# A change to a kernel

A Trainium2 kernel in raw Bass. Each change is traced through the code before it is run; then its result is given, and at the end why.

## The inputs

From the reference program:

~~~python
D_MODEL = 1024
BATCH = 1
SEQ = 1024
DEPTH = 2
DEC_BATCH = 8
DEC_SEQ = 4
PAST_LEN = 8192
PAGE_SIZE = 128
N_EVEN = (DEPTH + 1) // 2
N_ODD = DEPTH // 2
H_A = 4
DK_A = 128
DV_A = 128
CONV_W = 4
CHUNK_A = 64
G_B = 4
DG_B = 128
CHUNK_B = 128
H_C = 4
DK_C = 128
DV_C = 256
CHUNK_C = 64
D_FF = 4 * D_MODEL
EPS = 1e-6
QK_A = H_A * DK_A
V_A = H_A * DV_A
CONV_CH = 2 * QK_A + V_A
W_B = G_B * DG_B
D_IN_EVEN = CONV_CH + V_A + 2 * H_A + 2 * W_B
D_MIX_EVEN = V_A + W_B
QK_C = H_C * DK_C
V_C = H_C * DV_C
D_IN_ODD = 2 * QK_C + V_C + 2 * H_C + V_C
kernel_name = 'hybrid_gdn_sgu_mlstm_step'
~~~

The reference program's inputs, by name, type and shape:

~~~text
x_prompt: float32 [1, 1024, 1024]
x_sample: float32 [8, 4, 1024]
state_gdn: float32 [1, 8, 4, 128, 128]
state_gdn_conv: float32 [1, 8, 3, 1536]
state_mlstm_c: float32 [1, 8, 4, 128, 256]
state_mlstm_n: float32 [1, 8, 4, 128]
state_mlstm_m: float32 [1, 8, 4]
norm_g: float32 [2, 4, 1024]
w_in_even: float32 [1, 1024, 3080]
conv_w: float32 [1, 4, 1536]
a_log: float32 [1, 4]
dt_bias: float32 [1, 4]
gdn_norm_g: float32 [1, 128]
sgu_norm_g: float32 [1, 4, 128]
sgu_w: float32 [1, 4, 128, 128]
sgu_b: float32 [1, 4, 128]
w_out_even: float32 [1, 1024, 1024]
w_in_odd: float32 [1, 1024, 3080]
gate_b_odd: float32 [1, 8]
mlstm_norm_g: float32 [1, 256]
w_out_odd: float32 [1, 1024, 1024]
w_ff1: float32 [2, 1024, 4096]
w_ff2: float32 [2, 4096, 1024]
~~~

## The kernel

This version passes the check below. Parts that the changes do not touch are left out, as marked.

~~~python
from contextlib import ExitStack
import concourse.bass as bass
from concourse import mybir
F32 = mybir.dt.float32
F32R = mybir.dt.float32r
ALU = mybir.AluOpType
ACT = mybir.ActivationFunctionType
P = 128
D = 1024
KT = D // P
NP = 1024
NB, LS = 8, 4
NS = NB * LS
T = NP + NS
TILES = NP // P
H = 4
DFF = 4 * D
CONVW = 4
NCONV = 12
NCH = 24
# ... lines 21 to 28 left out
FK = 4
# ... lines 30 to 37 stand in the diff
         ("post", 0, 1, 3, "A"), ("pre", 1, 1, 0, "A"), ("post", 1, 0, 1, "B"), ("pre", 1, 0, 2, "B"),
         ("post", 1, 1, 1, "B"), ("pre", 1, 1, 2, "B"), ("post", 1, 0, 3, "A"), ("post", 1, 1, 3, "B")]
PRE = [e for e, n in enumerate(NORMS) if n[0] == "pre"]
# ... lines 41 to 51 left out
class Plan:
    def __init__(self):
        self.units, self.order, self.jobs = [], [], {}
        self.schedule()
        self.count()
    def unit(self, kind, l, g, a, k=0):
        u = len(self.units)
        self.units.append((kind, l, g, a, k))
        rows = [[("d", u, p)] for p in range(PIECES[g])]
        if kind == "out" and OUT_NORM[l, g] in (2, 12):
            rows[-1].append(("sq", OUT_NORM[l, g], a))
        if kind == "f2" and a == FG - 1:
            per = KT // PIECES[g]
            ends = {0: 6, 1: 7} if k == 0 else {0: 3, 1: 7}
# ... lines 66 to 76 stand in the diff
        rows = []
        for f in range(f0, f1):
            for k in range(FK):
                rows += self.unit("f1", l, g, f, k)
            for k in range(FK):
                rows += self.unit("f2", l, g, f, k)
        return rows
    def mix(self, rows, side):
        done = 0
        for i, row in enumerate(rows):
            self.order += row
            upto = (i + 1) * len(side) // len(rows)
            self.order += side[done:upto]
            done = upto
        self.order += side[done:]
    def norm(self, e, squares=True):
        kind = NORMS[e][0]
        out = [("sq", e, c) for c in range(KT)] if squares else []
        out.append(("on", e))
        nxt = e + 1 if kind == "post" and e < 14 else None
        for c in range(KT):
            out.append(("ap" if kind == "post" else "pr", e, c))
            if nxt is not None and c:
                out.append(("sq", nxt, c - 1))
        if nxt is not None:
            out.append(("sq", nxt, KT - 1))
            out += self.norm(nxt, False)
        return out
    @staticmethod
    def gdn(tiles):
        out = []
        for i, t in enumerate(tiles):
            if i == 0:
                out += [("gx", t), ("gx2", t), ("g", t, "act", 0), ("g", t, "sum", 0)]
            out += [("g", t, s, 0) for s in ("dec", "kk", "kT", "l0")]
            more = i + 1 < len(tiles)
            if more:
                out.append(("gx", t + 1))
            for q in range(1, LEVELS):
                out += [("g", t, "la", q), ("g", t, "lb", q)]
                if q == 2:
                    out.append(("g", t, "gact", 0))
                if q == 4 and more:
                    out.append(("g", t + 1, "act", 0))
            out += [("g", t, s, 0) for s in ("zw", "vn", "o")]
            if more:
                out.append(("g", t + 1, "sum", 0))
            out.append(("g", t, "oT", 0))
            if more:
                out.append(("gx2", t + 1))
        return out
    @staticmethod
    def gdn_sample():
        t = TILES
        out = [("gx", t), ("gx2", t)] + [("g", t, s, 0) for s in ("act", "sum", "dec", "kk", "kT", "l0")]
        out += [("g", t, "la", 1), ("g", t, "lb", 1), ("g", t, "gact", 0), ("g", t, "zw", 0)]
        for j in range(2):
            out += [("gs", "vn", j), ("gs", "o", j), ("gs", "u", 2 * j), ("gs", "u", 2 * j + 1)]
        out += [("gs", "end", 0), ("g", t, "oT", 0)]
        return out
    @staticmethod
    def ml(tiles):
        out = []
        for t in tiles:
            out += [("mx", t), ("rest",), ("rest",)]
            if t < TILES:
                out += [("m", t, s) for s in ("mA", "mB", "mC", "mD", "mE", "mF")]
            else:
                out += [("m", t, s) for s in ("mA", "mB", "mC")]
                for h in range(H):
                    out += [("ms", "num", h, 0), ("ms", "dc", h, 0), ("ms", "dc", h, 1)]
                out += [("ms", "end", 0, 0), ("m", t, "mF")]
# ... lines 149 to 180 stand in the diff
        evac = {"act_evac": 0, "dve_evac": 0}
        begun, self.ends = set(), {}
        for item in self.order:
# ... lines 184 to 199 left out
            for key in keys:
# ... lines 201 to 203 left out
                if wide and slot % 2:
                    slot = (slot + 1) % 4
# ... lines 206 to 210 left out
                slot = (slot + len(banks)) % 4
            for o in ended:
                key = (item[1], o) if item[0] == "d" else o
                rank += 1
# ... lines 215 to 224 stand in the diff
def build(nc, x_prompt, x_sample, state_gdn, state_gdn_conv, state_mlstm_c, state_mlstm_n, state_mlstm_m,
# ... lines 226 to 229 left out
    with ctx:
        sems = {}
        def S(name):
            if name not in sems:
                sems[name] = ctx.enter_context(nc.semaphore(name))
            return sems[name]
# ... lines 236 to 243 left out
        arena = sb("arena", [P, 12608])
        relu2 = sb("relu2", [P, 2, GN[1]])
# ... lines 246 to 251 left out
        ones = sb("ones", [P, P])
# ... lines 253 to 263 left out
        par = sb("par", [P, P])
# ... lines 265 to 268 left out
        cols = sb("cols", [P, TILES + 1, 6, H])
# ... lines 270 to 278 left out
        epsc = sb("epsc", [P, 1])
# ... lines 280 to 282 left out
        h1hi = nc.alloc_sbuf_tensor_at("h1hi", [P, FK, GN[1]], F32R, offset=ff_at)
        h1lo = nc.alloc_sbuf_tensor_at("h1lo", [P, FK, GN[1]], F32R, offset=ff_at + 4 * FK * GN[1])
        def carve(region, *shapes, at=0):
            out = []
            for shape in shapes:
                size = 1
                for s in shape:
                    size *= s
                v = region[:, at:at + size]
                if len(shape) > 1:
                    names = "abcd"[:len(shape)]
                    v = v.rearrange("p (" + " ".join(names) + ") -> p " + " ".join(names),
                                    **dict(zip(names, shape)))
                out.append(v)
                at += size
            assert at <= region.shape[1], at
            return out
        xc2, pout2, sgw_in, tails, csT, before3, tail_tm = carve(
            ffh, (2, XR), (2, GN[1]), (H, P), (NCONV, 27), (NCONV, 24), (NCONV, 3), (512,))
        def ACC(name, g):
# ... lines 303 to 309 stand in the diff
        def gdn_map(t):
            n = P if t < TILES else NS
            keys = ["X", "QH", "SQ", "RB", "DT", "QD", "XX", "RW", "KD", "RU", "VB"]
# ... lines 313 to 339 left out
        def M4(i):
            return MB[:, i, :].rearrange("p (h n) -> p h n", h=4)
        def out_of(key, g):
            b = PLAN.jobs[key]["bank"]
            return DB[:, b:b + 2, 0:272] if g else DB[:, b, 0:512]
        def like(v, g):
            return v[:, 0:GN[1]].rearrange("p (a n) -> p a n", a=2) if g else v[:, 0:GN[0]]
        def tok(t):
            g = 0 if t < 4 else 1
            n = P if t < TILES else NS
            c0 = t * P - G0[g]
            return g, slice(c0, c0 + n), n
# ... lines 352 to 364 left out
        def evac_wait(eng, key):
            sem, v = PLAN.jobs[key]["read"]
            eng.wait_ge(S(sem), v)
# ... lines 368 to 375 stand in the diff
                    src = w_ff2[l][a * FK * P:(a + 1) * FK * P, 2 * k * P:2 * (k + 1) * P]
# ... lines 377 to 383 left out
                if u >= 2:
# ... lines 385 to 390 stand in the diff
                return pe.matmul(out, lhsT, rhs, start=start, stop=stop)
            def begin(key):
                for other in PLAN.jobs[key]["before"]:
                    evac_wait(pe, other)
# ... lines 395 to 398 left out
            def inputs_ready(kind, l, g, t):
                if kind == "in":
                    e = {(0, 0): 0, (0, 1): 1, (1, 0): 5, (1, 1): 9}[l, g]
                    pe.wait_ge(S("h_split"), KT * PRE.index(e) + t + 1)
                elif kind == "f1":
                    e = {(0, 0): 3, (0, 1): 7, (1, 0): 11, (1, 1): 13}[l, g]
                    pe.wait_ge(S("h_split"), KT * PRE.index(e) + t + 1)
# ... lines 406 to 437 left out
                        last.then_inc(S("job_done"), 1)
# ... lines 439 to 447 stand in the diff
                for k in range(KT):
                    last = pe.transpose(MB[:, b + k // 4, (k % 4) * P:(k % 4) * P + n],
                                        x_tm[0:n, slot, k * P:(k + 1) * P], ident[0:n, 0:n])
                last.then_inc(S("x_turned"), 1)
            def misc(name):
# ... lines 453 to 469 left out
                else:
                    q = int(name[-1])
                    pe.wait_ge(S("conv_done"), 2 * NCONV)
# ... lines 473 to 487 left out
            def gate(l, g):
# ... lines 489 to 492 left out
                for i, t in enumerate(range(*GT[g])):
                    _, c, n = tok(t)
                    for k in range(KT):
                        for q, (x, w) in enumerate(((hhi, wg_hi), (hlo, wg_hi), (hhi, wg_lo))):
                            last = mm(DB[0:n, b, i * 8:(i + 1) * 8], x[g][:, k, c], w[:, k, :],
                                      start=k == 0 and q == 0, stop=k == KT - 1 and q == 2)
# ... lines 499 to 505 stand in the diff
                        pe.wait_ge(S("x_cpA"), TILES + 1)
# ... lines 507 to 514 left out
                    if g:
                        smp = cols[0:NS, TILES, 5, :]
                        mm(MB[0:NS, 0, 32:36], triUS[:, :], smp)
# ... lines 518 to 524 stand in the diff
                        b, c = (1, j * P) if t < TILES else (2, 0)
                        last = pe.transpose(MB[0:H, b, c:c + n], cols[0:n, t, 0, :], ident[0:n, 0:n])
                    last.then_inc(S("gc_rows"), 1)
            def gdn(t, step, q):
# ... lines 529 to 533 left out
                w = lambda name, v=t + 1: pe.wait_ge(S("g_" + name), v)
# ... lines 535 to 545 stand in the diff
                        w("on", t)
# ... lines 547 to 573 left out
                elif step == "l0":
# ... lines 575 to 581 stand in the diff
                elif step == "la":
# ... lines 583 to 586 left out
                        s(last, "t2")
# ... lines 588 to 593 stand in the diff
                            if q < lv - 1:
# ... lines 595 to 634 left out
            def gdn_sample(step, j):
# ... lines 636 to 655 left out
                elif step == "u":
# ... lines 657 to 662 left out
                    for q in range(2):
# ... lines 664 to 670 stand in the diff
                        for part in range(2):
# ... lines 672 to 678 stand in the diff
                        for q, r in enumerate((AR, LWR, MR)):
# ... lines 680 to 687 left out
            def ml(t, step):
# ... lines 689 to 692 left out
                s = lambda ins, name: ins.then_inc(S("g_" + name), 1)
# ... lines 694 to 803 left out
        def _(act):
            A_ = act.activation
            steps_done = [0]
            def own(ins):
                steps_done[0] += 1
                ins.then_inc(S("act_step"), 1)
                return steps_done[0]
            def after(k):
                act.wait_ge(S("act_step"), k)
            def hi(u):
# ... lines 814 to 818 left out
                A_(whi[:, u % 2, :], wst[:, u % 2, :], ACT.Copy).then_inc(S("w_hi"), 1)
            def done(key):
                act.wait_ge(S("job_done"), PLAN.jobs[key]["done"])
            def in_end(u, l, g, c):
                i = PLAN.in_rank[u]
                b, n = i % 2, GN[g]
                if l == 0 and c < NCONV:
# ... lines 826 to 833 stand in the diff
                        A_(row[:, 3:275], DB[:, bank, 0:272], ACT.Copy)
                        A_(row[:, 275:515], DB[:, bank + 1, 0:240], ACT.Copy)
# ... lines 836 to 838 left out
                else:
                    if l == 0:
                        func = (ACT.Silu if c < 16 else ACT.Gelu) if g == 0 else ACT.Copy
                    else:
                        func = ACT.Copy if c < 16 else ACT.Sigmoid
                    if i >= 2:
# ... lines 845 to 853 stand in the diff
                if kind == "in":
                    in_end(u, l, g, a)
                elif kind == "out":
# ... lines 857 to 866 left out
                    A_(like(ACC(name, g)[:, a, :], g), out_of(key, g), ACT.Copy).then_inc(S("act_evac"), 1)
                elif kind == "f1":
                    f = PLAN.ff1_rank[u]
                    if a == 0 and k == 0:
                        count = {(0, 0): 48, (0, 1): 72, (1, 0): 96, (1, 1): 96}[l, g]
                        for b in range(2):
                            act.wait_ge(S(f"stored{b}"), 16 * (count // 2))
# ... lines 874 to 877 left out
# ... lines 878 to 884 stand in the diff
                A_(ACC("AB"[g], g)[:, 4:8, c], M4(2 * (t % 2) + 1)[:, :, 0:n], ACT.Copy).then_inc(S("x_cpB"), 1)
            def misc(name):
# ... lines 887 to 891 left out
                if name == "par":
                    A_(par[:, :], DB[:, b, 0:P], ACT.Copy).then_inc(S("act_evac"), 1)
                elif name == "csT":
                    A_(csT.rearrange("p a b -> p (a b)"), DB[:, b, 0:NCONV * 24], ACT.Copy).then_inc(S("act_evac"), 1)
                else:
# ... lines 897 to 899 left out
                    A_(tail_tm[0:27], DB[0:27, b, :], ACT.Copy).then_inc(S("act_evac"), 1)
            def square(e, c):
# ... lines 902 to 906 left out
                if kind == "pre":
                    if e < 2:
                        act.wait_ge(S("x_cpA" if c < 4 else "x_cpB"), GT[g][1])
                    else:
                        act.wait_ge(S("x_new"), KT * POST.index(e - 1) + c + 1)
# ... lines 912 to 932 left out
            def gate(l, g):
# ... lines 934 to 947 left out
            def softplus(name, z, v):
# ... lines 949 to 951 left out
                A_(gtmp[:, 1, :], gtmp[:, 2, :], ACT.Ln, bias=1.0).then_inc(S(name), 1)
            def gdn_prep(g, i):
                sl = slice(*GT[g])
                t0 = GT[g][0]
                if i == 0:
                    evac_wait(act, ("gate", 0, g))
                    A_(cols[:, sl, 1, :], gates[:, sl, 0:4], ACT.Sigmoid).then_inc(S("gexp"), 1)
                    if g == 0:
                        act.wait_ge(S("hvec_loaded"), 16 * 3)
                        A_(hvec[:, 2, :], hvec[:, 0, :], ACT.Exp).then_inc(S("gexp"), 1)
                    softplus("g_softplus", "z_ready", g)
                elif i == 1:
                    act.wait_ge(S("gc_ready"), 2 * g + 1)
                    A_(cols[:, sl, 2, :], cols[:, sl, 0, :], ACT.Exp).then_inc(S("gexp"), 1)
                    act.wait_ge(S("gc_ready"), 2 * g + 2)
                    A_(cols[:, sl, 3, :], cols[:, sl, 3, :], ACT.Exp)
                    last = A_(cols[:, t0:t0 + 4, 4, :], MB[:, 0, 36:52].rearrange("p (t h) -> p t h", h=H), ACT.Exp)
# ... lines 969 to 975 stand in the diff
                        last = A_(GR[0:H, 512:544], MB[0:H, 2, 0:NS], ACT.Copy)
                    last.then_inc(S("gr_rows"), 1)
            def gdn(t, step, q):
# ... lines 979 to 982 left out
                s = lambda ins, name: ins.then_inc(S("g_" + name), 1)
# ... lines 984 to 993 left out
                elif step == "gact" and g:
                    w("xgate", 16 * (t + 1))
# ... lines 996 to 1005 stand in the diff
# ... lines 1006 to 1020 left out
                elif step == "kT":
# ... lines 1022 to 1028 stand in the diff
                elif step == "zw":
# ... lines 1030 to 1041 left out
            def out_squares(t):
# ... lines 1043 to 1049 left out
                A_(small[0:n, 5, :], small[0:n, 4, :], ACT.Exp, scale=-0.5).then_inc(S("g_ossr"), 1)
            def gdn_sample(step, j):
                m = gdn_map(TILES)
                if step == "vn":
                    act.wait_ge(S("g_vnew"), TILES + 1 + j)
                    A_(m["VN"][0:NS, 2 * j:2 * j + 2], M4(1)[0:NS, 2 * j:2 * j + 2], ACT.Copy)\
                        .then_inc(S("g_vns"), 1)
                elif step == "end":
                    act.wait_ge(S("g_ofb"), TILES + 1)
                    A_(hhi[1][:, 4:8, tok(TILES)[1]], m["X"][:, 16:20], ACT.Copy).then_inc(S("g_hib"), 1)
                    out_squares(TILES)
            def ml_prep(g, i):
                if i == 0:
                    softplus("g_softplus", "z_ready", 2 + g)
                elif i == 1:
# ... lines 1065 to 1067 left out
                    for part, dst in enumerate((IR, LF)):
                        last = A_(dst[0:H, 0:512], MB[0:H, part, :], ACT.Copy)
# ... lines 1070 to 1079 stand in the diff
                        A_(cum[:, t0:t0 + 4, lo_:lo_ + 4],
                           MB[:, 3, 0:48].rearrange("p (t c) -> p t c", c=12)[:, :, lo_:lo_ + 4], func, scale=sc)
# ... lines 1082 to 1084 left out
                    A_(keepb[:, :, 0:nk], MB[:, 2, 0:H * (4 + NB)].rearrange("p (h k) -> p h k", h=H)[:, :, 0:nk],
                       ACT.Copy).then_inc(S("m_cum"), 1)
            def ml(t, step):
# ... lines 1088 to 1090 left out
                s = lambda ins, name: ins.then_inc(S("g_" + name), 1)
# ... lines 1092 to 1173 left out
        def _(dve):
            TT, STT = dve.tensor_tensor, dve.scalar_tensor_tensor
            steps_done = [0]
            def link(ins):
                steps_done[0] += 1
                ins.then_inc(S("dve_step"), 1)
                dve.wait_ge(S("dve_step"), steps_done[0])
# ... lines 1181 to 1190 left out
            def done(key):
                dve.wait_ge(S("job_done"), PLAN.jobs[key]["done"])
            def gain(l, q, c):
                return par[:, (l * 4 + q) * KT + c:(l * 4 + q) * KT + c + 1]
            def h1_rest(u):
                f = PLAN.ff1_rank[u]
                _, l, g, a, k = PLAN.units[u]
# ... lines 1198 to 1204 stand in the diff
                i = PLAN.in_rank[u]
                b, n = i % 2, GN[g]
# ... lines 1207 to 1210 left out
                cw = [par[:, 64 + j * NCONV + c:65 + j * NCONV + c] for j in range(CONVW)]
                if g:
                    dve.wait_ge(S("conv_done"), ci - 1)
                    dve.tensor_copy(row[:, 0:3], before3[:, c, :])
                    if c == 0:
# ... lines 1216 to 1233 stand in the diff
                    dve.tensor_copy(before3[:, c, :], row[:, 512:515]).then_inc(S("conv_done"), 1)
# ... lines 1235 to 1243 left out
            def unit_end(key):
# ... lines 1245 to 1249 left out
                elif kind == "f2":
                    oc = 2 * k + o
                    v = like(ACC(FF_ACC[l, g], g)[:, oc, :], g)
                    if a == 0:
# ... lines 1254 to 1257 left out
                        dve.tensor_copy(v, out_of(key, g)).then_inc(S("dve_evac"), 1)
                    else:
                        done(key)
                        TT(v, out_of(key, g), v, ALU.add).then_inc(S("dve_evac"), 1)
# ... lines 1262 to 1265 left out
            def square(e, c):
# ... lines 1267 to 1269 left out
                if c == 0:
                    if e:
                        done(("on", e - 1))
                    ins = dve.tensor_copy(ssum[:, 0:n], sq2[:, 0, 0:n])
                else:
                    dve.wait_ge(S("squares_added"), r)
                    ins = TT(ssum[:, 0:n], ssum[:, 0:n], sq2[:, c % 2, 0:n], ALU.add)
# ... lines 1277 to 1290 left out
            def pre(e, c):
# ... lines 1292 to 1297 left out
                def rest(k):
                    dve.wait_ge(S("h_hi"), KT * PRE.index(e) + k + 1)
                    TT(hlo[g][:, k, :], hf2[:, k % 2, 0:n], hhi[g][:, k, :].bitcast(F32), ALU.subtract)\
                        .then_inc(S("h_split"), 1)
# ... lines 1302 to 1309 left out
            def misc(name):
# ... lines 1311 to 1319 left out
            def gate(l, g):
# ... lines 1321 to 1323 left out
            def gdn_prep(g, i):
# ... lines 1325 to 1343 left out
                elif i == 1:
# ... lines 1345 to 1356 left out
                    TT(cols[:, sl, 2, :], cols[:, sl, 2, :], cols[:, sl, 1, :], ALU.mult).then_inc(S("g_cols"), 1)
                    if g == 0:
                        dve.memset(St, 0.0).then_inc(S("g_state"), 1)
            def gdn(t, step, q):
# ... lines 1361 to 1365 left out
                w = lambda name, v=t + 1: dve.wait_ge(S("g_" + name), v)
# ... lines 1367 to 1374 stand in the diff
                    w("E")
# ... lines 1376 to 1455 left out
            def gdn_sample(step, j):
                m = gdn_map(TILES)
                n = NS
                if step == "u":
                    h = j
                    ss = m["SS"][:, h % 2]
                    dve.wait_ge(S("g_vns"), TILES + 1 + h // 2)
                    if h:
                        dve.wait_ge(S("gs_ds"), h)
                    TT(m["VNM"][0:n], bcm(m["VN"][0:n, h], [n, NB, P]), bcl(rowmask[:, :], [n, NB, P]), ALU.mult)\
                        .then_inc(S("gs_vm"), 1)
                    dve.wait_ge(S("g_o"), TILES + 1 + h // 2)
                    link(TT(ss, ss, bcl(gls[:, :].rearrange("p (b h) -> p b h", h=H)[:, :, h], [P, NB, P]), ALU.mult))
                    dve.wait_ge(S("gs_ds"), h + 1)
                    for q in range(2):
                        last = TT(ss[:, 4 * q:4 * q + 4], ss[:, 4 * q:4 * q + 4], M4(3 * q), ALU.add)
                    last.then_inc(S("gs_new"), 1)
                elif step == "end":
                    c = tok(TILES)[1]
                    dve.wait_ge(S("g_hib"), TILES + 1)
                    TT(hlo[1][:, 4:8, c], m["X"][:, 16:20], hhi[1][:, 4:8, c].bitcast(F32), ALU.subtract)
                    head_out(TILES)
# ... lines 1478 to 1533 left out
            def ml(t, step):
# ... lines 1535 to 1661 left out
        def _(pool):
            dma = pool.dma_start
# ... lines 1664 to 1704 left out
            def constants():
# ... lines 1706 to 1732 left out
                for q in range(LEVELS):
# ... lines 1734 to 1736 left out
                    pat = lambda a: [[a, P // (2 * w)], [0, w]]
# ... lines 1738 to 1750 stand in the diff
                dma(proj[l][c, :, G0[g]:G0[g] + n], pout2[:, i % 2, 0:n]).then_inc(S(f"stored{i % 2}"), 16)
            def unit_end(key):
                u = key[0]
# ... lines 1754 to 1762 stand in the diff
                        send(u, l, g, a)
                else:
                    evac_wait(pool, key)
                    send(u, l, g, a)
            def xl_load(e, c):
# ... lines 1768 to 1774 left out
                dma(xl[:, c % 2, 0:n], xd[g][c]).then_inc(S(f"xl{c % 2}"), 16)
            def norm_sum(e):
# ... lines 1777 to 1780 left out
                else:
# ... lines 1782 to 1784 left out
                    else:
                        pool.wait_ge(S("x_new"), KT * (POST.index(e - 1) + 1))
                    dma(xd[g][:, :, :].rearrange("k p n -> p k n"), ACC(name, g)).then_inc(S(f"spilled{g}"), 16)
            def gdn_x(t, late):
# ... lines 1789 to 1792 left out
                    .then_inc(S(name), 16)
# ... lines 1794 to 1799 stand in the diff
                    pool.wait_ge(S("spilled1"), 16)
                    pool.wait_ge(S("h_split"), 2 * KT)
                    evac_wait(pool, ("misc", "csT"))
# ... lines 1803 to 1809 stand in the diff
                if t == TILES:
# ... lines 1811 to 1817 left out
            def gdn(t, name, q):
                if name == "dec":
                    n = tok(t)[2]
                    VB = gdn_map(t)["VB"]
                    pool.wait_ge(S("g_vsr"), t + 1)
                    if t == 0:
                        pool.wait_ge(S("sgw_loaded"), 16 * (4 + NB))
                    pool.tensor_tensor(VB[0:n], VB[0:n], GSG[0:n], ALU.mult).then_inc(S("g_vb"), 1)
                    if t == TILES:
                        pool.wait_ge(S("g_vb"), t + 1)
                        dma(sguv_s[0].rearrange("b s c -> (b s) c"), VB[0:NS].rearrange("p g c -> p (g c)"))\
                            .then_inc(S("sguv_out"), 16)
                elif name == "oT" and t == TILES - 1:
                    pool.wait_ge(S("g_state"), TILES + 1)
                    dma(gdn_p[0, 0].rearrange("h k v -> k h v"), St).then_inc(S("state_out"), 16)
            def gdn_sample(name, h):
                if name == "u":
                    ss = gdn_map(TILES)["SS"][:, h % 2]
                    pool.wait_ge(S("gs_new"), h + 1)
                    dma(gdn_s[0, :, h].rearrange("b k v -> k b v"), ss).then_inc(S(f"gs_out{h % 2}"), 16)
                    if h < 2:
                        pool.wait_ge(S(f"gs_out{h}"), 16)
                        dma(ss, state_gdn[0, :, h + 2].rearrange("b k v -> k b v")).then_inc(S(f"gs_in{h}"), 16)
# ... lines 1841 to 1872 left out
            def ml(t, name):
                if t == TILES - 1 and name == "mF":
                    pool.wait_ge(S("g_state"), mixed("state", TILES + 1))
                    dma(c_p[0, 0].rearrange("h k v -> k h v"), CN[:, :, 0:DV]).then_inc(S("state_out"), 16)
                    with nc.allow_non_contiguous_dma("512 numbers"):
                        dma(n_p[0, 0].rearrange("h k -> k h").unsqueeze(2), CN[:, :, DV:DV + 1])\
                            .then_inc(S("state_out"), 16)
            def ml_sample(name, h, half):
                if name == "dc" and half:
                    cs = ml_map(TILES)["CS"][:, h % 2]
                    pool.wait_ge(S("ms_upd"), (h + 1) * NB)
                    dma(c_s[0, :, h].rearrange("b k v -> k b v"), cs[:, :, 0:DV]).then_inc(S(f"cs_out{h % 2}"), 16)
# ... lines 1885 to 1890 left out
            def y_out(t):
# ... lines 1892 to 1895 left out
                dma(dst, ystage[0:n, t % 2, :]).then_inc(S(f"y_stored{t % 2}"), 16)
            start()
            constants()
            for item in PLAN.order:
# ... lines 1900 to 1907 stand in the diff
                    dma(conv_p[0, 0][:, q * 512:(q + 1) * 512], tail_tm[0:3]).then_inc(S("tails_out"), 16)
                    dma(conv_s[0].rearrange("b j c -> (b j) c")[:, q * 512:(q + 1) * 512], tail_tm[3:27])\
# ... lines 1910 to 1949 left out
def kernel(**inputs):
# ... lines 1951 to 1956 left out
    for name in _INS:
        a = _np.ascontiguousarray(inputs[name])
        arrays[f"in_{name}_dram"] = a
        args.append(nc.dram_tensor(f"in_{name}_dram", a.shape, _mybir.dt.from_np(a.dtype), kind="ExternalInput").ap())
    for i, shape in enumerate(_OUTS):
        args.append(nc.dram_tensor(f"out_{i}_dram", shape, _mybir.dt.float32, kind="ExternalOutput").ap())
# ... lines 1963 to 1965 left out
~~~

## The check

Each version is built for the chip and then run in the instruction-level simulator with its race detector on. The run must end, and the outputs must be finite and agree with the reference within bounds. A version can fail by a data race, a semaphore race, a deadlock, NaN or inf, wrong values, a read of memory that it has not written, or a refusal by the build. The simulator fills memory that was never written with NaN and refuses most reads of bytes that still belong to an earlier tile.

## Change 1, to the kernel above

~~~diff
--- before.py
+++ after.py
@@ -30,8 +30,11 @@
 GN = (512, 512 + NS)
 G0 = (0, 512)
 PARTS = (((0, 512),), ((0, 272), (272, 272)))
-PIECES = (2, 4)
+PIECES = (4, 4)
 GT = ((0, 4), (4, TILES + 1))
+SEQ_A = [0, 20, 1, 21, 2, 22, 3, 4, 5, 6, 7, 8, 9, 10, 11, 23]
+SEQ_B = list(range(12, 20))
+SEQ_1 = [c for i in range(NCONV) for c in (i, NCONV + i)]
 XR = 3 + 512 + NB * (3 + LS)
 NORMS = [("pre", 0, 0, 0, "A"), ("pre", 0, 1, 0, "B"), ("post", 0, 0, 1, "A"), ("pre", 0, 0, 2, "A"),
          ("post", 0, 0, 3, "A"), ("pre", 1, 0, 0, "A"), ("post", 0, 1, 1, "B"), ("pre", 0, 1, 2, "B"),
@@ -66,11 +69,11 @@
             for o in range(2):
                 rows[ends[o] // per].append(("sq", FF_NORM[l, g], 2 * k + o))
         return rows
-    def linear(self, kind, l, g):
+    def linear(self, kind, l, g, seq=None, gate=None):
         rows = []
-        for c in range(NCH if kind == "in" else KT):
+        for i, c in enumerate(seq or range(NCH if kind == "in" else KT)):
             rows += self.unit(kind, l, g, c)
-            if kind == "in" and c == 1:
+            if i == gate:
                 rows[-1].append(("gate", l, g))
         return rows
     def ff(self, l, g, f0=0, f1=FG):
@@ -149,32 +152,46 @@
         return out
     def schedule(self):
         add = self.order.extend
-        add([("misc", "par")] + [("x", t) for t in range(4)])
+        rest = lambda n: [("rest",)] * n
+        add([("x", t) for t in range(4)] + [("misc", "par")])
         add(self.norm(0))
-        side = [("x", t) for t in range(4, TILES + 1)] + [("misc", "csT")] + self.norm(1) + [("misc", "sgw")]
-        side += [("gp", 0, i) for i in range(3)]
-        self.mix(self.linear("in", 0, 0), side)
-        self.mix(self.linear("in", 0, 1), self.gdn(range(0, 4)))
-        rest = [("gp", 1, i) for i in range(3)] + self.gdn(range(4, 8)) + self.gdn_sample()
+        side = [("x", t) for t in range(4, TILES + 1)] + [("misc", "csT")] + self.norm(1) + rest(3)
+        self.mix(self.linear("in", 0, 0, SEQ_A, 2), side)
+        rows = self.linear("in", 0, 0, SEQ_B) + self.linear("in", 0, 1, SEQ_1, 2)
+        side = [("gp", 0, 0), ("gx", 0), ("misc", "sgw")] + rest(1) + [("gp", 0, 1)] + rest(1) + [("gp", 0, 2)]
+        side += rest(1) + [("gp", 0, 3)] + self.gdn(range(0, 4))[1:]
+        self.mix(rows[:-3], side)
+        self.mix(rows[-3:], [])
+        side = [("gp", 1, 0), ("gx", 4)] + rest(2) + [("gp", 1, 1)] + rest(1) + [("gp", 1, 2)] + rest(1)
+        side += [("gp", 1, 3)] + self.gdn(range(4, 8))[1:] + self.gdn_sample()
         rows = self.linear("out", 0, 0)
         for q in range(3):
-            rows[4 * q + 3].append(("misc", f"tail{q}"))
-        self.mix(rows, rest[:16])
-        rest = rest[16:]
+            rows[8 * q + 7].append(("misc", f"tail{q}"))
+        self.mix(rows, side[:22])
         norm = self.norm(2, False)
-        self.mix([[i] for i in norm], rest[:24])
-        self.mix(self.ff(0, 0), rest[24:])
-        self.mix(self.linear("out", 0, 1), self.norm(4, False))
-        self.mix(self.linear("in", 1, 0), self.norm(6))
-        self.mix(self.ff(0, 1), [("mp", 0, i) for i in range(4)] + self.ml(range(0, 4)))
-        self.mix(self.linear("out", 1, 0), self.norm(8, False))
-        self.mix(self.linear("in", 1, 1), self.norm(10))
-        self.mix(self.ff(1, 0, 0, 6), [("mp", 1, i) for i in range(4)] + self.ml(range(4, TILES + 1)))
+        on2, on3 = norm.index(("on", 2)), norm.index(("on", 3))
+        a, b, c = side[22:24], side[24:32], side[32:34]
+        add(a)
+        self.mix([[i] for i in norm[on2:on3]], b)
+        self.mix([[i] for i in norm[on3:]], c)
+        rows = self.ff(0, 0)
+        self.mix(rows[:-8], side[34:])
+        self.mix(rows[-8:], [])
+        self.mix(self.linear("out", 0, 1), rest(2) + self.norm(4, False))
+        self.mix(self.linear("in", 1, 0, None, 3), self.norm(6) + rest(20))
+        rows = self.ff(0, 1)
+        self.mix(rows[:-12], [("mp", 0, i) for i in range(6)] + self.ml(range(0, 4)))
+        self.mix(rows[-12:], [])
+        self.mix(self.linear("out", 1, 0), rest(2) + self.norm(8, False))
+        self.mix(self.linear("in", 1, 1, None, 3), self.norm(10) + rest(20))
+        rows = self.ff(1, 0, 0, 6)
+        self.mix(rows[:-6], [("mp", 1, i) for i in range(6)] + self.ml(range(4, TILES + 1)))
+        self.mix(rows[-6:], [])
         self.mix(self.linear("out", 1, 1), [])
         rows = self.ff(1, 0, 6, 8)
-        self.mix(rows[:24], self.norm(12, False))
-        self.mix(rows[24:], [])
-        self.mix(self.ff(1, 1), self.norm(14, False) + [("y", t) for t in range(4)])
+        self.mix(rows[:48], rest(2) + self.norm(12, False))
+        self.mix(rows[48:], [])
+        self.mix(self.ff(1, 1), rest(2) + self.norm(14, False) + [("y", t) for t in range(4)] + rest(20))
         add(self.norm(15, False) + [("y", t) for t in range(4, TILES + 1)])
     def count(self):
         slot, last, rank = 0, {}, 0
@@ -215,10 +232,12 @@
                 evac[reader] += 1
                 self.jobs[key].update(done=rank, read=(reader, evac[reader]))
             self.ends[item] = [(item[1], o) if item[0] == "d" else o for o in ended]
-        self.in_rank, self.ff1_rank = {}, {}
+        self.in_rank, self.ff1_rank, self.after_conv = {}, {}, set()
         for u, (kind, l, g, a, k) in enumerate(self.units):
             if kind == "in":
                 self.in_rank[u] = len(self.in_rank)
+                if u and self.units[u - 1][:3] == ("in", 0, 0) and self.units[u - 1][3] < NCONV:
+                    self.after_conv.add(u)
             if kind == "f1":
                 self.ff1_rank[u] = len(self.ff1_rank)
 PLAN = Plan()
@@ -303,7 +322,7 @@
             region = accA if name == "A" else arena
             return region[:, 0:KT * GN[g]].rearrange("p (k n) -> p k n", k=KT)
         B_END = KT * GN[1]
-        x_tm, rows_in, cs_tm = carve(arena, (4, D), (P,), (NCONV * P,), at=B_END)
+        x_tm, rows_in, cs_tm = carve(arena, (5, D), (P,), (NCONV * P,), at=B_END)
         ystage = carve(arena, (2, D), at=B_END)[0]
         St, WT, GSG, GR, WTS, BROW, BROWS = carve(arena, (H, P), (H, P), (H, P), (GN[1],), (H, NS), (P,), (NS,),
                                                   at=10240)
@@ -368,8 +387,14 @@
         block = ctx.enter_context(nc.Block())
         @block.sync
         def _(sp):
+            def x_load(t):
+                if t >= 4:
+                    sp.wait_ge(S("x_turned"), t - 3)
+                sp.dma_start(x_tm[:, t % 4, :], x_prompt[0, t * P:(t + 1) * P, :])\
+                    .then_inc(S(f"x_loaded{t % 4}"), 16)
             for t in range(4):
-                sp.dma_start(x_tm[:, t, :], x_prompt[0, t * P:(t + 1) * P, :]).then_inc(S(f"x_loaded{t}"), 16)
+                x_load(t)
+            sp.dma_start(x_tm[0:NS, 4, :], x_sample.rearrange("b s d -> (b s) d")).then_inc(S("x_loaded4"), 16)
             for u, (kind, l, g, a, k) in enumerate(PLAN.units):
                 dst = wst[:, u % 2, :]
                 if kind == "f2":
@@ -385,6 +410,9 @@
                     sp.wait_ge(S("w_split"), u - 1)
                 sp.dma_start(dst.rearrange("p (a b) -> p a b", a=src.shape[1]), src)\
                     .then_inc(S(f"w_loaded{u % 2}"), 16)
+                if u == 1:
+                    for t in range(4, TILES):
+                        x_load(t)
         @block.tensor
         def _(pe):
             def mm(out, lhsT, rhs, start=True, stop=True):
@@ -439,9 +467,9 @@
             def x_in(t):
                 g, c, n = tok(t)
                 b = 2 * (t % 2)
-                slot = t % 4
+                slot = t % 4 if t < TILES else 4
                 pe.wait_ge(S("ident_ready"), 1)
-                pe.wait_ge(S(f"x_loaded{slot}" if t < 4 else f"x_again{slot}"), 32 if t == TILES else 16)
+                pe.wait_ge(S(f"x_loaded{slot}"), 32 if 4 <= t < TILES else 16)
                 if t >= 2:
                     pe.wait_ge(S("x_cpA"), t - 1)
                     pe.wait_ge(S("x_cpB"), t - 1)
@@ -499,7 +527,7 @@
                 last.then_inc(S("job_done"), 1)
             def gdn_prep(g, i):
                 t0 = GT[g][0]
-                if i == 0:
+                if i == 1:
                     pe.wait_ge(S("consts_ready"), 1)
                     pe.wait_ge(S("cols_g"), (1, 3)[g])
                     if g == 0:
@@ -518,7 +546,7 @@
                         mm(MB[0:NS, 0, 68:72], blk4[:, :], smp)
                         last = mm(MB[:, 0, 72:104], ones[0:NS, :], gtmp[0:NS, 3, 0:32])
                     last.then_inc(S("cum_done"), 1)
-                elif i == 1:
+                elif i == 2:
                     pe.wait_ge(S("gc_ready"), 2 * g + 1)
                     for j, t in enumerate(range(*GT[g])):
                         n = tok(t)[2]
@@ -535,11 +563,13 @@
                 s = lambda ins, name: ins.then_inc(S("g_" + name), 1)
                 if step == "sum":
                     w("sq")
+                    if t in (0, 4):
+                        pe.wait_ge(S("gr_rows"), g + 1)
                     if t:
                         w("ofb", t)
                         w("vns", t)
-                    mm(M4(0)[:, :, 0:n], ones[:, :], m["SQ"][:, 0:4, :])
-                    s(mm(M4(1)[:, :, 0:n], ones[:, :], m["SQ"][:, 4:8, :]), "ss")
+                    s(mm(M4(0)[:, :, 0:n], ones[:, :], m["SQ"][:, 4:8, :]), "ss")
+                    s(mm(M4(1)[:, :, 0:n], ones[:, :], m["SQ"][:, 0:4, :]), "ss")
                 elif step == "dec":
                     pe.wait_ge(S("gr_rows"), g + 1)
                     if t:
@@ -575,7 +605,7 @@
                     w("A")
                     for p in range(2):
                         if p:
-                            w("rhs")
+                            w("ru")
                         for h in (2 * p, 2 * p + 1):
                             last = mm(M4(3 * p)[0:n, h % 2, 0:n], m["A"][0:n, h, :], ident[0:n, 0:n])
                         s(last, "t2")
@@ -588,6 +618,7 @@
                 elif step == "lb":
                     if q == 1:
                         w("qk")
+                        w("rhs")
                     for p in range(2):
                         w("t2s", base + 2 * q + 1 + p)
                         for h in (2 * p, 2 * p + 1):
@@ -664,7 +695,7 @@
                         last = mm(MB[:, 3 * q, :], m["KD"][0:n, h, :], m["VNM"][0:n, 4 * q:4 * q + 4, :])
                     last.then_inc(S("gs_ds"), 1)
             def ml_prep(g, i):
-                if i == 0:
+                if i == 1:
                     pe.wait_ge(S("m_g"), g + 1)
                     for j, t in enumerate(range(*GT[g])):
                         n = tok(t)[2]
@@ -672,7 +703,7 @@
                             b, c = (part, j * P) if t < TILES else (2, part * NS)
                             last = pe.transpose(MB[0:H, b, c:c + n], cols[0:n, t, part, :], ident[0:n, 0:n])
                     last.then_inc(S("m_rows"), 1)
-                elif i == 2:
+                elif i == 5:
                     pe.wait_ge(S("m_lw"), g + 1)
                     for j, t in enumerate(range(*GT[g])):
                         _, c, n = tok(t)
@@ -826,8 +857,13 @@
                     ci = g * NCONV + c
                     if ci >= 2:
                         act.wait_ge(S("conv_done"), ci - 1)
+                    if i >= 2:
+                        act.wait_ge(S(f"stored{b}"), 16 * (i // 2))
                     done((u, 0))
                     row, bank = xc2[:, ci % 2], PLAN.jobs[u, 0]["bank"]
+                    if c == 0:
+                        evac_wait(act, ("misc", "par"))
+                    A_(like(pout2[:, b], g), out_of((u, 0), g), ACT.Copy, scale=par[:, 100 + c:101 + c])
                     if g == 0:
                         last = A_(row[:, 3:3 + n], DB[:, bank, 0:n], ACT.Copy)
                     else:
@@ -845,9 +881,10 @@
                         act.wait_ge(S(f"stored{b}"), 16 * (i // 2))
                     done((u, 0))
                     A_(like(pout2[:, b], g), out_of((u, 0), g), func).then_inc(S("act_evac"), 1)
-                if l == 0 and g == 0 and 1 <= c <= NCONV:
-                    act.wait_ge(S("conv_y"), c)
-                    A_(pout2[:, (i - 1) % 2, 0:n], pout2[:, (i - 1) % 2, 0:n], ACT.Silu).then_inc(S("conv_act"), 1)
+                if u in PLAN.after_conv:
+                    act.wait_ge(S("conv_y"), PLAN.units[u - 1][3] + 1)
+                    y = pout2[:, (i - 1) % 2, 0:GN[0]]
+                    A_(y, y, ACT.Silu).then_inc(S("conv_act"), 1)
             def unit_end(key):
                 u = key[0]
                 kind, l, g, a, k = PLAN.units[u]
@@ -878,7 +915,9 @@
                     done(key)
                     A_(like(relu2[:, f % 2], g), out_of(key, g), ACT.Relu).then_inc(S("act_evac"), 1)
                     evac_wait(act, key)
-                    A_(h1hi[:, k, 0:GN[g]], relu2[:, f % 2, 0:GN[g]], ACT.Square).then_inc(S("h1_hi"), 1)
+                    r = relu2[:, f % 2, 0:GN[g]]
+                    after(own(A_(h1hi[:, k, 0:GN[g]], r, ACT.Square)))
+                    A_(r, r, ACT.Square).then_inc(S("h1_hi"), 1)
             def x_in(t):
                 g, c, n = tok(t)
                 act.wait_ge(S("x_turned"), t + 1)
@@ -969,7 +1008,7 @@
                     if g:
                         last = A_(gls[:, :], MB[:, 0, 72:104], ACT.Exp)
                     last.then_inc(S("gexp"), 1)
-                else:
+                elif i == 2:
                     act.wait_ge(S("gc_rows"), g + 1)
                     last = A_(GR[0:H, 0:512], MB[0:H, 1, :], ACT.Copy)
                     if g:
@@ -996,10 +1035,11 @@
                     A_(X[:, 12:16, :], X[:, 12:16, :], ACT.Silu)
                     s(A_(X[:, 16:20, :], X[:, 16:20, :], ACT.Gelu), "gact")
                 elif step == "sum":
-                    w("ss")
-                    A_(m["RB"][:, 0:4], M4(0)[:, :, 0:n], ACT.Ln, bias=epsc[:, :])
-                    after(own(A_(m["RB"][:, 4:8], M4(1)[:, :, 0:n], ACT.Ln, bias=epsc[:, :])))
-                    s(A_(m["RB"], m["RB"], ACT.Exp, scale=-0.5), "rb")
+                    for q in (1, 0):
+                        rb = m["RB"][:, 4 * q:4 * q + 4]
+                        w("ss", 2 * t + 2 - q)
+                        after(own(A_(rb, M4(1 - q)[:, :, 0:n], ACT.Ln, bias=epsc[:, :])))
+                        s(A_(rb, rb, ACT.Exp, scale=-0.5), "rb")
                 elif step == "dec":
                     w("bc")
                     s(A_(m["E"], M4(2)[:, :, 0:n], ACT.Exp), "E")
@@ -1022,7 +1062,9 @@
                     w("kT")
                     w("vT")
                     for h in range(H):
-                        A_(m["RU"][0:n, h, :], M4(3)[0:n, h, :], ACT.Copy, scale=cols[0:n, t, 1, h:h + 1])
+                        last = A_(m["RU"][0:n, h, :], M4(3)[0:n, h, :], ACT.Copy, scale=cols[0:n, t, 1, h:h + 1])
+                    s(last, "ru")
+                    for h in range(H):
                         A_(m["RW"][0:n, h, :], M4(2)[0:n, h, :], ACT.Copy, scale=cols[0:n, t, 2, h:h + 1])
                         last = A_(m["KD"][0:n, h, :], M4(2)[0:n, h, :], ACT.Copy, scale=cols[0:n, t, 3, h:h + 1])
                     s(last, "rhs")
@@ -1070,10 +1112,10 @@
                         if g:
                             last = A_(dst[0:H, 512:544], MB[0:H, 2, part * NS:(part + 1) * NS], ACT.Copy)
                     last.then_inc(S("m_rows_sb"), 1)
-                elif i == 2:
+                elif i == 3:
                     act.wait_ge(S("m_keep_in"), g + 1)
                     A_(KPR[0:H, 0:4 + g * NB], KPR[0:H, 0:4 + g * NB], ACT.Exp).then_inc(S("m_keep"), 1)
-                else:
+                elif i == 5:
                     act.wait_ge(S("m_cols"), 2 * g + 2)
                     t0 = GT[g][0]
                     for lo_, func, sc in ((0, ACT.Copy, 1.0), (4, ACT.Exp, 1.0), (8, ACT.Exp, -1.0)):
@@ -1198,7 +1240,6 @@
                 n = GN[g]
                 r = relu2[:, f % 2, 0:n]
                 dve.wait_ge(S("h1_hi"), f + 1)
-                link(TT(r, r, r, ALU.mult))
                 TT(h1lo[:, k, 0:n], r, h1hi[:, k, 0:n].bitcast(F32), ALU.subtract)\
                     .then_inc(S("h1_split"), 1)
             def conv(u, g, c):
@@ -1216,18 +1257,13 @@
                         evac_wait(dve, ("misc", "csT"))
                     link(dve.tensor_copy(smp[:, :, 0:3], csT[:, c, :].rearrange("p (b s) -> p b s", s=3)))
                 evac_wait(dve, (u, 0))
-                if i >= 2:
-                    dve.wait_ge(S(f"stored{b}"), 16 * (i // 2))
-                for j in range(CONVW):
+                for j in range(CONVW - 1):
                     parts = [(y[:, 0:512], row[:, j:j + 512])]
                     if g:
                         parts.append((ys, smp[:, :, j:j + LS]))
                     for o, x in parts:
-                        if j == 0:
-                            ins = dve.tensor_scalar(o, x, cw[0], None, ALU.mult)
-                        else:
-                            ins = STT(o, x, cw[j], o, ALU.mult, ALU.add)
-                    if j < CONVW - 1:
+                        ins = STT(o, x, cw[j], o, ALU.mult, ALU.add)
+                    if j < CONVW - 2:
                         link(ins)
                 ins.then_inc(S("conv_y"), 1)
                 if g == 0:
@@ -1367,8 +1403,9 @@
                 s = lambda ins, name: ins.then_inc(S("g_" + name), 1)
                 gc, beta, gl = cols[0:n, t, 0, :], cols[0:n, t, 1, :], cols[0:n, t, 4, :]
                 if step == "sum":
-                    w("rb")
+                    w("rb", 2 * t + 1)
                     s(TT(QH[:, 4:8], X[:, 4:8], m["RB"][:, 4:8], ALU.mult), "kn")
+                    w("rb", 2 * t + 2)
                     s(STT(QH[:, 0:4], X[:, 0:4], QSCALE, m["RB"][:, 0:4], ALU.mult, ALU.mult), "qn")
                 elif step == "dec":
                     mp, mn = (maskpos, masknegT) if n == P else (maskposS, masknegTS)
@@ -1738,13 +1775,6 @@
                     step(affine(v[:, :, 1, :], pat(-2 * w), ALU.is_ge, 0.0, 0, 1))
                     step(affine(v[:, :, 1, :], pat(2 * w), ALU.is_ge, 0.0, w - 1, -1))
                 pool.sem_inc(S("consts_ready"), 1)
-            def x_load(t):
-                if t >= 4:
-                    pool.wait_ge(S("x_turned"), t - 3)
-                    if t < TILES:
-                        dma(x_tm[:, t - 4, :], x_prompt[0, t * P:(t + 1) * P, :]).then_inc(S(f"x_again{t - 4}"), 16)
-                    else:
-                        dma(x_tm[0:NS, 0, :], x_sample.rearrange("b s d -> (b s) d")).then_inc(S("x_again0"), 16)
             def send(u, l, g, c):
                 i = PLAN.in_rank[u]
                 n = GN[g]
@@ -1754,9 +1784,10 @@
                 kind, l, g, a, k = PLAN.units[u]
                 if kind != "in":
                     return
-                if l == 0 and g == 0 and 1 <= a <= NCONV:
-                    pool.wait_ge(S("conv_act"), a)
-                    send(u - 1, l, g, a - 1)
+                if u in PLAN.after_conv:
+                    c = PLAN.units[u - 1][3]
+                    pool.wait_ge(S("conv_act"), c + 1)
+                    send(u - 1, 0, 0, c)
                 if l == 0 and a < NCONV:
                     if g:
                         pool.wait_ge(S("conv_y"), NCONV + a + 1)
@@ -1794,6 +1825,9 @@
                 if late:
                     if t:
                         pool.wait_ge(S("g_lo"), t)
+                    if t == 0:
+                        for b in range(2):
+                            pool.wait_ge(S(f"stored{b}"), 16 * 12)
                     load(12, 20, "g_xgate")
                     return
                 if t == 0:
@@ -1803,7 +1837,7 @@
                     evac_wait(pool, ("misc", "par"))
                 if t in (0, 4):
                     for b in range(2):
-                        pool.wait_ge(S(f"stored{b}"), 16 * 12 * (tok(t)[0] + 1))
+                        pool.wait_ge(S(f"stored{b}"), 16 * (len(SEQ_A) // 2, NCH)[tok(t)[0]])
                 if t:
                     pool.wait_ge(S("g_qn"), t)
                     pool.wait_ge(S("g_vT"), t)
@@ -1900,8 +1934,6 @@
                 if item[0] == "d":
                     for key in PLAN.ends[item]:
                         unit_end(key)
-                elif item[0] == "x":
-                    x_load(item[1])
                 elif item[0] == "misc" and item[1].startswith("tail"):
                     q = int(item[1][-1])
                     evac_wait(pool, item)
~~~

### Trace

1. Hunks in order.
 - `PIECES` becomes (4, 4); `SEQ_A`, `SEQ_B` and `SEQ_1` are new channel orders.
 - `linear` takes `seq` and `gate`.
 - `schedule` is rewritten, with `rest` items and new splits.
 - `after_conv` records units that follow a group-0 conv unit.
 - `x_tm` grows from 4 to 5 slots in `arena`.
 - The x loads move from Pool to SP (`x_loaded0..4`).
 - PE: `gdn_prep`/`ml_prep` steps are renumbered, "sum" posts `ss` twice, and `ru` is split from `rhs`.
 - ACT: conv tap 3 is written into `pout2`, Silu is keyed on `after_conv`, the f1 square is done in place in `relu2`, and `rb` is posted twice.
 - DVE: one square and conv tap 3 are dropped, with the conv's `stored` wait.
 - Pool: `x_load` is removed, sends are keyed on `after_conv`, and `gx`/`gx2` have new `stored` waits.

2. Sequences. `SEQ_A` has channels 0 to 11 plus 20 to 23, 16 units. `SEQ_B` has 12 to 19, 8 units. Together they cover 24 once each. `SEQ_1` interleaves 0..11 with 12..23. `gate=2` fires once per group; `SEQ_B` passes None, and `i == None` never holds. With 4 pieces, `rows[8 * q + 7]` gives rows 7, 15 and 23 of 32, the end of every second unit, as 4q+3 did with 2 pieces. `ends` over `per` = 2 gives rows 3 and 3, or 1 and 3, in range. This closes.

3. x loading. Are the first loads ordered? SP loads slots 0 to 3 and slot 4, then the weights of units 0 and 1, then x 4..7 behind `x_turned` t-3. PE turns x 0..3 before needing weights itself, and the weights of units 0 and 1 are queued before SP's first `x_turned` wait, so x_turned can reach 4. Slots are reused after their turn, and x 4..7 wait for 32 on `x_loaded{t % 4}`. Slot 4 is written with 32 rows and waited at 16. Nothing circular.

4. `arena`. B_END = 8*544 = 4352. Five slots end at 9472, `rows_in` at 9600, `cs_tm` at 11136, below 12608. `St` starts at 10240, so `cs_tm` now overlaps St and WT. The printed St memset sits in DVE `gdn_prep` i == 1, for gp(0,·), planned after `csT`. Whether every wait in between covers PE's read of `cs_tm` lies in lines left out; the plan order puts misc csT before it on PE.

5. Conv tap. `cw[3]` is par[64 + 36 + c] = par[100 + c], the column ACT uses as scale. Tap 3 multiplies row[3:515], the unshifted PSUM value, so the sum is the same. ACT waits `stored{b}` for 16*(i//2) before writing `pout2[b]`; DVE waits the unit's ACT evacuation before its STT. The wait removed from DVE reappears on ACT.

6. Silu and send. Unit 1 (channel 20) follows unit 0 (channel 0): ACT waits conv_y 1, Pool waits conv_act 1 and sends unit 0, then unit 1. Unit 15 (channel 23) follows unit 14 (channel 11): conv_act 12. Unit 16's predecessor is channel 23, not in the set. Send order equals rank order and ACT never waits on something behind itself. Sound.

7. f1. ACT squares r into `h1hi`, waits on itself, then squares r in place and posts `h1_hi`; DVE subtracts afterwards. The own-step wait closes the read-then-overwrite on `relu2`. Split `ss`: first post is M4(0) holding keys (SQ 4:8); ACT's q=1 reads M4(0) at 2t+1 and q=0 reads M4(1) at 2t+2; `rb` follows the same counts in DVE. Consistent.

8. `stored` waits on Pool. `gx` at t == 0 waits 16*(16//2) = 128 on both parities, which is units 0 to 15. Where does `("gx", 0)` fall? The second mix has rows of SEQ_B, 8*4 = 32, then 24*4 = 96, total 128, less 3 = 125. The side starts gp 0, gx 0, sgw, rest, gp 1, rest, gp 2, rest, gp 3: nine items, gx 0 at index 1. All of SEQ_A's rows are already in the order, and unit 14 is sent at unit 15's end. So 8 sends per parity are queued before; 128 is reachable.

9. `("gx2", 0)`. `self.gdn(range(0, 4))[1:]` drops only gx 0, so index 9 is gx2 0. The new lines are `if t == 0:` / `pool.wait_ge(S(f"stored{b}"), 16 * 12)`, that is 192 on each parity: units 0 to 23, all of SEQ_B included. Does row 31, the end of unit 23, come before index 9 of the side?

10. Counting. LEVELS is not printed; take 7 for a 128-row inverse. A tile with a successor emits 4 + 1 + 12 + 1 + 1 + 3 + 1 + 1 + 1 = 25, the last 21, plus 4 at the start: 100. Less the first and plus nine, the side is 108. Index 9 goes out when (i+1)*108//125 reaches 10, at i+1 = 12, row 11. Row 11 is the last piece of unit 18. With no level items at all the side would still be about 60, and i+1 = 21, before row 31. The result does not depend on LEVELS.

11. Values there. Pool has sent units 0 to 18: even ranks 0..18 are 10 sends, `stored0` = 160; odd ranks 1..17 are 9, `stored1` = 144. The wait asks 192 of both. The sends of units 19 to 23 are `dma = pool.dma_start` in Pool's own `unit_end`, reached by `for item in PLAN.order` after the gx2 item. No other printed line increments `stored0` or `stored1`. Pool therefore waits for DMAs that stand behind its own wait. The dispatch line for gx2 is left out, but `gdn_x(t, late)` sits in Pool's block and loads `g_xgate` there.

12. Spread. ACT at rank 20 waits `stored0` 160, which arrives; at rank 21 it waits `stored1` 16*10 = 160 and gets 144, so ACT stops too. PE and DVE then run out of evacuated banks and squared inputs. The Trainium skill's hang page names an unsatisfiable set of semaphore waits as a usual cause of a hang.

13. Weighing. The `cs_tm`/St overlap is only a possibility, and orders through unprinted waits. The gx2 wait is certain on every schedule, since it is one engine's program order against its own later sends. The forecast is a hang in the middle of SEQ_B, with Pool at 160 and 144 against 192.

Verdict before the run: it deadlocks (chance of passing: 4 in 100).

### Result

The version deadlocked.

~~~text
DeadlockException: Deadlock detected!
simulate(): machine quiescent with 52 timeline(s) still parked — deadlock:
  core 0 I-116: parked on SemWait { wait: SyncWait { sync_type: semaphore, id: 108, ant_name: Some("w_split"), wait_mode: sem_ge_imm, wait_value: Some(24), wait_reg: None }, receive_overhead_ns: 0 }
  core 0 I-1757: parked on SemWait { wait: SyncWait { sync_type: semaphore, id: 144, ant_name: Some("g_inv"), wait_mode: sem_ge_imm, wait_value: Some(5), wait_reg: None }, receive_overhead_ns: 29 }
  core 0 I-19190: parked on SemWait { wait: SyncWait { sync_type: semaphore, id: 208, ant_name: Some("stored1"), wait_mode: sem_ge_imm, wait_value: Some(160), wait_reg: None }, receive_overhead_ns: 4 }
  core 0 I-23236: parked on SemWait { wait: SyncWait { sync_type: semaphore, id: 197, ant_name: Some("w_hi"), wait_mode: sem_ge_imm, wait_value: Some(24), wait_reg: None }, receive_overhead_ns: 7 }
[cut]
~~~

## Trying a fix

Steps 9 to 12 found it: the cut message parks `stored1` at 160, ACT's rank 21, because Pool's `("gx2", 0)` wants 192 ahead of SEQ_B's remaining sends. A repair must order that item after unit 23; lowering the count would load unwritten gate channels.

~~~diff
--- before.py
+++ after.py
@@ -161,5 +161,7 @@
         side = [("gp", 0, 0), ("gx", 0), ("misc", "sgw")] + rest(1) + [("gp", 0, 1)] + rest(1) + [("gp", 0, 2)]
         side += rest(1) + [("gp", 0, 3)] + self.gdn(range(0, 4))[1:]
-        self.mix(rows[:-3], side)
+        split = len(SEQ_B) * PIECES[0]
+        self.mix(rows[:split], side[:9])
+        self.mix(rows[split:-3], side[9:])
         self.mix(rows[-3:], [])
         side = [("gp", 1, 0), ("gx", 4)] + rest(2) + [("gp", 1, 1)] + rest(1) + [("gp", 1, 2)] + rest(1)
~~~

The nine preparation items now spread over SEQ_B's 32 rows, and `("gx2", 0)` comes after row 0 of unit 24. All 24 group-0 sends then precede it, twelve per parity, so 192 is reachable. The 99 remaining items share 93 rows, close to the old 100 over 96. The main risk is a second fault that the stop hid: the renumbered `mp` steps or the `cs_tm` overlap with `St`, both resting on left-out waits. Chance of passing: 71 in 100.

The patched version passed the check.

The run confirms that ordering `("gx2", 0)` after unit 23's send removes the deadlock; the patched version was not run on a chip. The patch cures the fault and leaves the 192 wait in place. It gives up overlap: with `LEVELS` taken as 7, rows 0 to 31 of the failing version carried 18 items of `self.gdn(range(0, 4))[1:]`, and now carry none. Items behind `("gx2", 0)` may wait for its load, and those waits for group 0 are left out. The feared second fault did not appear.

## Why change 1 failed

A queue that runs in order cannot be released by stores that it issues only after its own wait. The Trainium skill's DMA page puts a DMA's semaphore wait on the issuing sequencer, before dispatch, so a chip would hang too. Before the change, all 24 group-0 units stood in an earlier `mix` than `gdn(range(0, 4))`, and the old wait for twelve stores per parity in `gx` at t = 0 came after their sends.

The trace in hindsight. The forecast was right. Steps 9 to 11 decided it, and their counts hold. Step 12 predicted ACT stopping at rank 21, which the message bears out, though Pool's own wait for 192 is not among the printed entries and rests on the count and on the passing patch; its "run out of evacuated banks and squared inputs" is a guess that the printed entries do not show. `LEVELS` and the dispatch of gx2 are left out, but step 10's bound of row 20 without level items makes the finding independent of `LEVELS`. Step 4's overlap of `cs_tm` with St and WT also stands in the patched version, where the race detector reported nothing; the waits ordering it are not all printed, and no chip run shows it.

To carry over. When a change adds a wait on stores issued by the same in-order queue, place the wait in that queue's merged order and count how many of those sends come before it.
